# A change to a kernel

A Trainium2 kernel in raw Bass. Each change is traced through the code before it is run; then its result is given, and at the end why.

## The inputs

From the reference program:

~~~python
D_MODEL = 1024
BATCH = 1
SEQ = 512
DEPTH = 1
GRID_W = 64
CTX_LEN = 256
D_MIX = D_MODEL
C_CONV = D_MIX // 2
CONV_K = 31
N_HEADS = 8
QK_NOPE = 64
QK_ROPE = 32
V_DIM = 64
Q_LORA = 384
KV_LORA = 256
D_FF = 2816
FFN_K = 3
Q_BLOCK = 128
ROPE_THETA = 10000.0
LN_EPS = 1e-5
ALPHA = (2 * DEPTH) ** 0.25
BETA = (8 * DEPTH) ** -0.25
D_IN = 2 * C_CONV + Q_LORA + KV_LORA + QK_ROPE
SOFTMAX_SCALE = (QK_NOPE + QK_ROPE) ** -0.5
F32 = jnp.float32
RMS_EPS = 1e-6
N_ATTN_HEADS = 8
ATTN_HEAD_DIM = 64
ATTN_W = N_ATTN_HEADS * ATTN_HEAD_DIM
IDX_HEADS = 16
IDX_DIM = 32
IDX_Q = IDX_HEADS * IDX_DIM
TOPK_MAX = 256
Q_BLOCK_2 = 64
N_BUCKETS = 32
MAX_DISTANCE = 128
RWKV_HEADS = 8
RWKV_HEAD = 64
RWKV_W = RWKV_HEADS * RWKV_HEAD
DECAY_LORA = 64
ICLR_LORA = 64
GATE_LORA = 128
RWKV_IN = 3 * RWKV_W + DECAY_LORA + ICLR_LORA + GATE_LORA
GN_EPS = 64e-5
RWKV_START = 3 * ATTN_W + IDX_Q + IDX_DIM + IDX_HEADS
N_IN = RWKV_START + RWKV_IN + 2 * D_MODEL
N_EXPERTS = 64
N_GROUPS = 8
def setup_inputs(seed=0):
    out = dict(first_inputs(seed))
    for name, value in second_inputs(seed + 1).items():
        if name != "x":
            out[name + "_2"] = value
    return out
def setup_inputs(seed=0):
    import zlib
    import numpy as np
    out = dict(_drawn_inputs(seed))
    spreads = {}
    factors = {'conv_dw_b': 3.715,
     'conv_ln_b': 4.115,
     'q_norm_g': 5.28,
     'kv_norm_g': 3.186,
     'norm1_g_2': 3.768,
     'k_k_2': 64.0,
     'k_a_2': 5.123,
     'lnx_g_2': 36.528,
     'lnx_b_2': 44.16,
     'final_g_2': 7.494,
     'conv_ln_g': 2.814,
     'rel_bias_2': 5.876,
     'decay_up_2': 4.434,
     'norm2_g_2': 8.0,
     'router_bias_2': 7.524}
    for name, (base, spread) in spreads.items():
        noise = np.random.default_rng([zlib.crc32(name.encode()), seed]).standard_normal(out[name].shape)
        drawn = base * np.exp(spread * noise) if base else spread * noise
        out[name] = jnp.asarray(drawn.astype(out[name].dtype))
    for name, factor in factors.items():
        out[name] = (out[name] * factor).astype(out[name].dtype)
    return out
~~~

## The kernel

This version passes the check below. Parts that the changes do not touch are left out, as marked.

~~~python
from contextlib import ExitStack
import numpy as np
import concourse.bass as bass
from concourse import mybir
F32 = mybir.dt.float32
I32 = mybir.dt.int32
U32 = mybir.dt.uint32
ALU = mybir.AluOpType
ACT = mybir.ActivationFunctionType
AX = mybir.AxisListType
P = 128
D = 1024
KD = D // P
T = 512
NT = T // P
CTX = 256
NCT = CTX // P
# ... lines 18 to 21 left out
HEADS, QK_NOPE, QK_ROPE, V_DIM = 8, 64, 32, 64
# ... lines 23 to 35 left out
    at = 0
# ... lines 37 to 50 left out
        self.sem, self.n = ctx.enter_context(nc.semaphore(name)), 0
    def by(self, instruction, step=1):
        instruction.then_inc(self.sem, step)
        self.n += step
        return self.n
def link(engine, instruction, signal):
    engine.wait_ge(signal.sem, signal.by(instruction))
class Program:
    pass
class Memory:
# ... lines 61 to 64 left out
        for i, (at, size) in enumerate(self.free):
# ... lines 66 to 77 left out
    def release(self, *names):
        for name in names:
            at, n, _ = self.place[name]
            self.free.append((at, n))
        merged = []
        for at, n in sorted(x for x in self.free if x[1]):
            if merged and merged[-1][0] + merged[-1][1] == at:
                merged[-1] = (merged[-1][0], merged[-1][1] + n)
            else:
                merged.append((at, n))
        self.free = merged
def setup(nc, ctx, dram):
    K = Program()
    K.dram = dram
    arena = ctx.enter_context(nc.sbuf_tensor("arena", [P, ARENA], F32))
    K.memory = Memory(arena, ARENA)
    K.dma_signal = lambda name: Signal(nc, ctx, name)
    sb = K.buffer = K.memory.buffer
    K.flag = lambda name: Signal(nc, ctx, name)
    K.ident = sb("ident", [P, P])
    K.ones = sb("ones", [P, P])
    K.cols = sb("cols", [P, NCOLS])
    K.ws = sb("ws", [P, 2, WS_COLS])
    K.mod = sb("mod", [P, MOD, 2])
    K.fold = sb("fold", [P, 8, KD])
    K.res = sb("res", [P, NT, D])
    K.row = sb("row", [P, 4, D])
    K.stats = sb("stats", [P, 6, 2, 6])
    K.mv = sb("mv", [P, 6, 2])
    K.rstd = sb("rstd", [P, 6])
    K.psum = ctx.enter_context(nc.psum_tensor("psum", [P, 8 * 512], F32))
    K.bank = [K.psum[:, 512 * i:512 * i + 512] for i in range(8)]
    K.ws_landed = [K.flag(f"ws_landed{i}") for i in range(2)]
    K.ws_issued = 0
    K.ws_freed = []
    K.ws_taken = 0
    K.act_step = K.flag("act_step")
    K.dve_step = K.flag("dve_step")
    K.pool_step = K.flag("pool_step")
    K.rows_landed = K.flag("rows_landed")
    return K
def new_signals(nc, K):
    K.past, K.past_owner = K.own, K.owner
    K.own, K.owner = [], ExitStack()
    K.ws_freed = [None] * len(K.ws_freed)
# ... lines 123 to 125 left out
    K.flag = signal
# ... lines 127 to 133 left out
def col(K, name, i=0, n=1):
    return K.cols[:, COLS[name] + i:COLS[name] + i + n]
def stream(K, sp, src):
    n = K.ws_issued
    if n >= 2 and K.ws_freed[n - 2]:
        sp.wait_ge(*K.ws_freed[n - 2])
    K.ws_landed[n % 2].by(sp.dma_start(K.ws[:, n % 2, 0:src.shape[1]], src), 16)
    K.ws_issued += 1
# ... lines 142 to 153 left out
def take(K, pe):
    n = K.ws_taken
    pe.wait_ge(K.ws_landed[n % 2].sem, 16 * (n // 2 + 1))
    K.ws_taken += 1
    return K.ws[:, n % 2, :]
# ... lines 159 to 162 left out
def free(K, signal, value=None):
# ... lines 164 to 179 left out
        last = pe.matmul(out[:, 2 * (4 * n + c):2 * (4 * n + c) + 2], rows[:, P * c:P * c + P], sel, start=True, stop=True)
    return last
def phase_modulate(nc, K, ctx):
    d, sb = K.dram, K.buffer
    K.h1 = K.buffer("h1", [P, KD, KEYS])
    K.stage = sb("ada_w_stage", [P, 4, WS_COLS])
    K.part = sb("ada_part", [P, 2, 512])
    cx = sb("cx", [P, NCT, D])
    K.vec, K.vec2, K.sel = sb("ada_vec", [P, KD, 32]), sb("ada_vec2", [P, KD, 32]), sb("ada_sel", [P, 2])
    K.sel_rows = sb("ada_sel_rows", [P, P])
    small = K.flag("small_landed")
    xin = [K.flag(f"x_landed{j}") for j in range(NT + NCT)]
    K.ada_in = [K.flag(f"ada_landed{i}") for i in range(4)]
# ... lines 193 to 203 left out
    with nc.Block() as block:
        @block.tensor
        def _(pe):
            def turn(n):
# ... lines 208 to 210 left out
                src, tiles = ((cx, NCT), (K.res, NT))[part]
# ... lines 212 to 254 left out
        def _(act):
            act.wait_ge(small.sem, 32)
# ... lines 257 to 289 left out
        def _(dve):
            dve.wait_ge(small.sem, 32)
            link(dve, dve.tensor_reduce(K.sel[:, :], K.ident[:, :].rearrange("p (j r) -> p r j", j=4)[:, 0:2, :], AX.X, ALU.add), K.dve_step)
            sel_done.by(dve.tensor_copy(K.sel_rows[:, :], K.sel[:, 0:1].to_broadcast([P, P])))
            tiles = [K.res[:, t, :] for t in range(NT)] + [cx[:, t, :] for t in range(NCT)]
# ... lines 295 to 302 left out
            for half in range(2):
                ks = slice(4 * half, 4 * half + 4)
# ... lines 305 to 315 left out
        self.K, self.conv = K, K.row[:, 2:4, :].rearrange("p a n -> p (a n)").rearrange("p (k t) -> p k t", k=4)
        self.next, self.last, self.left = [0] * 4, [None] * 4, 4 * CONV_K
    def more(self, dve, count, blocks):
        K, conv = self.K, self.conv
# ... lines 320 to 333 left out
    sb = K.buffer
    K.vpad = sb("vpad", [P, 4, T + 2 * PAD])
    K.cq = sb("cq", [P, KQ, T])
    K.ckv = sb("ckv", [P, KKV, KEYS])
    K.kr = sb("kr", [P, KEYS])
    K.rope = sb("rope", [P, 2, T])
# ... lines 340 to 349 left out
    K.tap = K.flag("conv_tap")
    K.taps = Taps(K)
# ... lines 352 to 501 left out
def phase_mix(nc, K, ctx):
    d = K.dram
    sb = K.buffer
    K.cat = sb("cat", [P, KD, T])
# ... lines 506 to 513 left out
    sig = K.flag
# ... lines 515 to 517 left out
    s_mm, mx, ex, pn = sig("scores"), sig("row_max"), sig("probs"), sig("probs_scaled")
# ... lines 519 to 535 left out
    UNITS, PAIRS = NT * HEADS, NT * HEADS // 2
    S = [K.psum[:, 1024 * i:1024 * i + KEYS] for i in range(2)]
    PT = K.psum[:, 2048:2048 + KEYS]
    MEAN = 19
    with nc.Block() as block:
        @block.tensor
        def _(pe):
# ... lines 543 to 563 left out
            def scores(n):
                qt, h = divmod(n, HEADS)
# ... lines 566 to 609 left out
        def _(act):
# ... lines 611 to 621 left out
            def exps(n):
                act.wait_ge(mx.sem, n + 1)
# ... lines 624 to 631 left out
            def output(p):
                qt, c = divmod(p, 4)
# ... lines 634 to 720 left out
def project_tokens(K, pe, lhs, tiles, per, mm, after, used, early, spare=None):
# ... lines 722 to 741 left out
        last = products(NT - 1, 1, range(per * tile, per * tile + per))
# ... lines 743 to 755 left out
        last = pe.transpose(K.psum[:, D * t + P * k:D * t + P * k + P], src[:, t, P * k:P * k + P], K.ident[:, :])
# ... lines 757 to 762 left out
KH = KD // 2
LO, HI = slice(0, EARLY), slice(EARLY, T)
def mix_tokens(K, dve, pair, mixed):
    lo, hi = slice(P * pair, P * pair + P), slice(EARLY + P * pair, EARLY + P * pair + P)
    b11, b12, b21, b22 = K.h[:, 0:KH, lo], K.h[:, 0:KH, hi], K.h[:, KH:KD, lo], K.h[:, KH:KD, hi]
    t1, t2, t4 = (x[:, :, lo] for x in K.h_mixed)
# ... lines 769 to 794 left out
        last = pe.matmul(out, w[:, k, :], x[:, k, :], start=(k == 0), stop=(k == KH - 1))
# ... lines 796 to 808 left out
    d, sb, sig = K.dram, K.buffer, K.flag
    K.h = sb("h", [P, KD, T])
    gated = sb("gated", [P, D])
    K.hmid = sb("hmid", [P, NF + 2, T])
    K.taps, K.taps_in = sb("ffn_taps", [P, NF, 8]), sig("taps_landed")
    K.h_mixed = [sb(f"h_mixed{i}", [P, KH, EARLY]) for i in range(3)]
    K.mixed, K.w_mixed, K.first_mm = sig("tokens_mixed"), sig("weights_mixed"), sig("up_first_summed")
    K.quarter_sets = (0, 1536)
# ... lines 817 to 868 left out
def down_products(K, pe, t, n, w, first=False, last=False):
# ... lines 870 to 875 left out
def phase_ffn_up(nc, K, ctx):
    d, sb, sig = K.dram, K.buffer, K.flag
    FIRST = 4
    aw = sb("ada2_stage", [P, 2, WS_COLS])
    K.arow = sb("arow", [P, 4, D])
# ... lines 881 to 885 left out
    at = K.ws_taken
# ... lines 887 to 893 left out
    with nc.Block() as block:
        @block.tensor
        def _(pe):
# ... lines 897 to 904 left out
            t1, t2, t4 = K.h_mixed
# ... lines 906 to 1065 left out
def phase_ffn_down(nc, K, ctx):
    d, sb, sig = K.dram, K.buffer, K.flag
# ... lines 1068 to 1076 left out
    with nc.Block() as block:
        @block.tensor
        def _(pe):
# ... lines 1080 to 1087 left out
            for t in range(NT):
                order = (3, 4, 2, 5) if t == NT - 1 else (2, 5, 3, 4)
                for n in order:
                    if t == 0 and n in (3, 4):
                        late[n] = take(K, pe).rearrange("p (k n) -> p k n", k=per)
# ... lines 1093 to 1111 left out
        def _(sp):
            early_in.by(sp.dma_start(spare[:, 0:per * D], d["w_down"][2]), 16)
            early_in.by(sp.dma_start(spare[:, per * D:], d["w_down"][5][:, 0:(NF - 5 * per) * D]), 16)
            for n in (3, 4):
                stream(K, sp, d["w_down"][n])
            spilled.by(sp.dma_start(d["mod_rows"], K.arow[0:1, :, :]), 16)
            sp.wait_ge(spilled.sem, 16)
            stream(K, sp, d["w_in2"][0])
            stream(K, sp, d["w_in2"][1])
# ... lines 1121 to 1126 left out
        def _(dve):
            for t in range(NT):
# ... lines 1129 to 1137 left out
                link(dve, dve.scalar_tensor_tensor(out=x, in0=x, scalar=K.mv[:, t, 0:1], in1=K.row[:, 1, :], op0=ALU.subtract, op1=ALU.mult), K.dve_step)
# ... lines 1139 to 1156 left out
    K.rows_expected = K.rows_landed.n
    K.memory.release("gated2", "z", "hmid", "w_down_early", "arow")
ZQ, ZK, ZIQ, ZIK, ZR, ZKK, ZV, ZWA, ZG, ZIW = 0, 4, 8, 12, 13, 17, 21, 25, 26, 27
NZ = 28
TOE = 640
def phase_in2(nc, K, ctx):
    d, sb, sig = K.dram, K.buffer, K.flag
    K.sga = sb("gates_a", [P, KD, T])
    K.z = sb("z2", [P, NZ, T])
    K.gw = sb("gate_w", [P, 2, KD * P])
    K.gw_in = [sig("gate_w_landed0"), sig("gate_w_landed1")]
    K.v2 = sb("v2", [P, NT, T])
    K.toe = sb("toe", [P, HEADS, T])
# ... lines 1170 to 1174 left out
    K.quarter_sets = (2048, 0)
    UNITS = NZ // 2 - 2
    sums = sb("in2_sums", [P, 2, 3 * KH * P])
    t1, t2, t3, t4 = (K.sga[:, 2 * i:2 * i + 2, :].rearrange("p a t -> p (a t)").rearrange("p (k t) -> p k t", k=KH) for i in range(4))
    at = K.ws_taken + 1
# ... lines 1180 to 1185 left out
    K.toe_dma = toe_dma
    filled = sig("expert_out_filled")
    v_bank = [K.bank[7], K.bank[3], K.bank[4], K.bank[5]]
    with nc.Block() as block:
        @block.tensor
        def _(pe):
            w = take(K, pe).rearrange("p (k m) -> p k m", k=KD)
# ... lines 1193 to 1197 left out
            for n in range(UNITS):
                if n % 2 == 0:
                    take(K, pe)
# ... lines 1201 to 1217 left out
                sixth_mm.by(product(pe, p6, total[:, 1], t2))
                product(pe, p5, total[:, 0], t1)
                third_mm.by(product(pe, p13, total[:, 2], K.h[:, KH:KD, HI]))
            w = take(K, pe).rearrange("p (k m) -> p k m", k=KD)
            for t in range(NT):
                if t == 0:
                    pe.wait_ge(plain_out[1].sem, 2)
                if t == 2:
                    pe.wait_ge(join4.sem, UNITS - 1)
# ... lines 1227 to 1231 left out
            pe.wait_ge(join4.sem, UNITS)
# ... lines 1233 to 1235 left out
        def _(sp):
# ... lines 1237 to 1241 left out
            for n in range(2, 7):
                stream(K, sp, d["w_in2"][n])
                fill(3)
            stream(K, sp, d["w_v2"])
# ... lines 1246 to 1250 left out
        def _(act):
            for b in (0, 2):
                act.wait_ge(plain.sem, b + 1)
                plain_out[0].by(act.activation(K.z[:, b, :], K.bank[b], ACT.Copy))
            for n in range(UNITS):
                act.wait_ge(first_mm.sem, n + 1)
                first_out.by(act.activation(rows(n)[:, 1, HI], quarters(K, n)[5], ACT.Copy))
            for t in range(NT):
                act.wait_ge(v_mm.sem, t + 1)
                v_out.by(act.activation(K.v2[:, t, :], v_bank[t], ACT.Copy))
            act.wait_ge(toe_mm.sem, 1)
            act.activation(line[:, 0:512], K.bank[0][0:HEADS, :], ACT.Copy)
            toe_sb.by(act.activation(line[:, 512:TOE], K.bank[1][0:HEADS, 0:TOE - 512], ACT.Copy))
        @block.vector
        def _(dve):
            b11, b12, b21, b22 = K.h[:, 0:KH, LO], K.h[:, 0:KH, HI], K.h[:, KH:KD, LO], K.h[:, KH:KD, HI]
            link(dve, dve.tensor_tensor(t1, b12, b11, ALU.subtract), mixed)
            mixed.by(dve.tensor_tensor(t3, b22, b12, ALU.subtract))
            link(dve, dve.tensor_tensor(t2, b22, t1, ALU.subtract), mixed)
            mixed.by(dve.tensor_tensor(t4, b21, t2, ALU.subtract))
# ... lines 1271 to 1275 left out
            for n in range(UNITS + 1):
# ... lines 1277 to 1281 left out
                if n + 1 < UNITS:
# ... lines 1283 to 1285 left out
                if n < UNITS:
# ... lines 1287 to 1296 left out
            toe_dma.by(pool.dma_start(d["toe_line"], line[:, :]), 16)
            pool.wait_ge(toe_dma.sem, 16)
    K.memory.release("relb", "hot", "toe_line", "in2_sums")
# ... lines 1300 to 1305 stand in the diff
    HALVES = IDX_HEADS // 2
    dots = K.ws[:, 0, :].rearrange("p (r j t) -> p r j t", r=4, j=2)
    ga_mm, ga_out = sig("gate_a_summed"), sig("gate_a_out")
    left = K.ws[:, 1, 0:T]
# ... lines 1310 to 1321 stand in the diff
    s_mm, lg, mx, ex, pn = sig("scores_2"), sig("logits_2"), sig("row_max_2"), sig("probs_2"), sig("probs_normed")
    t_pe, t_sb, pv, o_sb = sig("probs_turned_2"), sig("probsT_out_2"), sig("pv_summed_2"), sig("att_out_2")
    PAIRS = HEADS // 2
    UNITS = NT * PAIRS
    keys = lambda qt: P * (qt + 1)
    banks2 = lambda b, w: K.psum[:, 512 * b:512 * b + 1024].rearrange("p (h n) -> p h n", h=2)[:, :, 0:w]
    with nc.Block() as block:
        @block.tensor
        def _(pe):
            for t in range(NT):
                last = pe.transpose(K.bank[7][:, P * t:P * t + P], K.z[:, ZIW, P * t:P * t + P], K.ident[:, :])
            iw_mm.by(last)
            def index_dots(m):
                qt, g, a = 1 + m // HALVES, m % HALVES // 2, 64 * (m % 2)
                if m >= 3:
                    pe.wait_ge(ix_act.sem, m - 2)
                for j in range(2):
                    rows = slice(a + IDX_DIM * j, a + IDX_DIM * j + IDX_DIM)
                    last = pe.matmul(K.bank[2 * (m % 3) + j][:, 0:keys(qt)], K.z[rows, ZIQ + g, P * qt:P * qt + P],
                                     K.z[rows, ZIK, 0:keys(qt)], start=True, stop=True)
                ix_mm.by(last)
            def gate(m, ks):
                if ks[0] == 0:
# ... lines 1345 to 1347 left out
                    if m >= 2:
                        pe.wait_ge(ga_out.sem, m)
                for k in ks:
                    last = pe.matmul(K.bank[6 if m == 0 else 7], K.gw[:, m % 2, P * k:P * k + P], K.h[:, k, :], start=(k == 0), stop=(k == KD - 1))
                if ks[-1] == KD - 1:
                    ga_mm.by(last)
            pieces = 0
            for m in range(3 * HALVES):
# ... lines 1356 to 1359 left out
            pe.wait_ge(ix_act.sem, 3 * HALVES)
            def scores(n):
                qt, p = divmod(n, PAIRS)
                if n >= 2:
                    pe.wait_ge(lg.sem, n - 1)
                for h in range(2):
                    a = 64 * h
                    last = pe.matmul(K.bank[2 * (n % 2) + h][:, 0:keys(qt)], K.z[a:a + 64, ZQ + p, P * qt:P * qt + P],
                                     K.z[a:a + 64, ZK + p, 0:keys(qt)], start=True, stop=True)
                s_mm.by(last)
            def turn(n):
                qt = n // PAIRS
# ... lines 1372 to 1375 left out
                for h in range(2):
                    for k in range(qt + 1):
                        last = pe.matmul(K.bank[4 + h][:, P * k:P * k + P], prob[:, n % 2, h, P * k:P * k + P], shares[:, n % 2, h, :], start=True, stop=True)
                t_pe.by(last)
            def weigh(n):
                qt, p = divmod(n, PAIRS)
                pe.wait_ge(t_sb.sem, n + 1)
                if n == 0:
                    pe.wait_ge(ga_out.sem, 1)
                if p == 0 and qt:
                    pe.wait_ge(o_sb.sem, qt)
                for k in range(qt + 1):
                    for h in range(2):
                        a, c = 64 * h, 64 * (2 * p + h)
# ... lines 1390 to 1395 stand in the diff
                if n < UNITS - PAIRS:
                    gate(2 + n // 2, tuple(range(KD // 2)) if n % 2 == 0 else tuple(range(KD // 2, KD)))
                if 2 <= n <= UNITS + 1:
# ... lines 1399 to 1404 stand in the diff
            iw_out.by(act.activation(iw[:, :, :].rearrange("p t h -> p (t h)"), K.bank[7], ACT.Copy, scale=(IDX_HEADS * IDX_DIM) ** -0.5))
            for m in range(3 * HALVES):
                w = keys(1 + m // HALVES)
                act.wait_ge(ix_mm.sem, m + 1)
                if m >= 4:
                    act.wait_ge(ix_add.sem, 2 * (m - 3))
                ix_act.by(act.activation(dots[:, m % 4, :, 0:w], banks2(2 * (m % 3), w), ACT.Relu))
            for m in range(2):
                act.wait_ge(ga_mm.sem, m + 1)
                ga_out.by(act.activation(K.sga[:, m, :], K.bank[6 + m], ACT.Sigmoid))
            def exps(n):
                w = keys(n // PAIRS)
                act.wait_ge(mx.sem, n + 1)
# ... lines 1418 to 1422 left out
            def turned(n):
                w = keys(n // PAIRS)
                act.wait_ge(t_pe.sem, n + 1)
                if n >= 2:
                    act.wait_ge(pv.sem, n - 1)
                t_sb.by(act.activation(probT[:, n % 2, :].rearrange("p (h t) -> p h t", h=2)[:, :, 0:w], banks2(4, w), ACT.Copy))
# ... lines 1429 to 1434 stand in the diff
                if n < UNITS:
                    exps(n)
                if n >= 2:
                    turned(n - 2)
# ... lines 1439 to 1450 stand in the diff
                                      d["toe_line"].rearrange("h t -> (h t)").partition_broadcast(P)), 16)
            pool.wait_ge(K.toe_dma.sem, 32)
            src = d["toe_wide"][P - 1:P - 1 + P * (HEADS * TOE - 1)].rearrange("(p n) -> p n", p=P)
            for h in range(HEADS):
                K.toe_dma.by(pool.dma_start(K.toe[:, h, :], src[:, TOE * h:TOE * h + T]), 16)
            for qt in range(1, NT):
                pool.wait_ge(ix_add.sem, IDX_HEADS * qt)
                b = masked[qt - 1][:, P * qt:P * qt + P]
                diag.by(pool.affine_select(out=b, in_=b, compare_op=ALU.is_ge, fill=NEG, base=0, pattern=[[-1, P]], channel_multiplier=1))
            for n in range(UNITS):
# ... lines 1461 to 1466 left out
        def _(dve):
            dve.wait_ge(iw_out.sem, 1)
            for qt in range(1, NT):
                w, score = keys(qt), masked[qt - 1]
                for h in range(IDX_HEADS):
                    m = HALVES * (qt - 1) + h // 2
                    x = dots[:, m % 4, h % 2, 0:w]
                    dve.wait_ge(ix_act.sem, m + 1)
                    if h == 0:
                        ix_add.by(dve.tensor_scalar(score[:, :], x, iw[:, qt, 0:1], None, ALU.mult))
                    else:
                        dve.wait_ge(ix_add.sem, ix_add.n)
                        ix_add.by(dve.scalar_tensor_tensor(out=score[:, :], in0=x, scalar=iw[:, qt, h:h + 1],
                                                           in1=score[:, :], op0=ALU.mult, op1=ALU.add))
            def take_top(qt, r):
                w, score = keys(qt), masked[qt - 1]
                if r == 0:
                    dve.wait_ge(diag.sem, qt)
                src = left[:, 0:w] if r else score[:, :]
                link(dve, dve.max(top[:, :], src), K.dve_step)
                link(dve, dve.match_replace(left[:, 0:w], top[:, :], src, TAKEN), K.dve_step)
# ... lines 1488 to 1493 stand in the diff
                w = keys(qt)
                x = logit[:, n % 2, :, 0:w]
# ... lines 1496 to 1498 left out
                link(dve, dve.scalar_tensor_tensor(out=x, in0=banks2(2 * (n % 2), w), scalar=ATT_SCALE, in1=K.toe[:, 2 * p:2 * p + 2, T - w:T],
                                                   op0=ALU.mult, op1=ALU.add), lg)
                if qt:
                    link(dve, dve.tensor_tensor(x, x, masked[qt - 1][:, :].unsqueeze(1).to_broadcast([P, 2, w]), ALU.add), K.dve_step)
                mx.by(dve.tensor_reduce(nmax[:, 2 * n:2 * n + 2], x, AX.X, ALU.max, negate=True))
# ... lines 1504 to 1506 left out
            for n in range(UNITS + 1):
                if n < UNITS:
# ... lines 1509 to 1518 stand in the diff
DECAY = float(np.exp(-0.5))
M_D, M_F, M_DT, M_S, M_I, M_BLOCK = range(6)
def phase_recur(nc, K, ctx):
    d, sb, sig = K.dram, K.buffer, K.flag
    s = sig
    row = K.row[:, :, :].rearrange("p a n -> p (a n)")
# ... lines 1525 to 1531 stand in the diff
    sg, av, cs, pe_ = (tile(0), tile(11)), (tile(1), tile(12)), (tile(2), second[:, 0, :]), (tile(5), second[:, 1, :])
# ... lines 1533 to 1544 stand in the diff
    ksq, ss_mm, floored, nrm, made = s("k_squared"), s("k_squares_summed"), s("k_squares_floored"), s("k_norm"), s("chunk_operands")
    bo_in, bo_mm = s("bonus_in"), s("bonus_summed")
    EARLY_R = 3
# ... lines 1548 to 1560 stand in the diff
            def lora(c):
                if c == 0:
                    pe.wait_ge(tanh.sem, 2)
# ... lines 1564 to 1566 left out
                pe.matmul(K.bank[0], ups[:, 0, P * c:P * c + P], xw, start=True, stop=True)
                lo_mm.by(pe.matmul(K.bank[1], ups[:, 1, P * c:P * c + P], xw, start=True, stop=True))
            def gate(c):
                if c == 0:
                    pe.wait_ge(gsig.sem, 1)
                else:
                    pe.wait_ge(g_out.sem, c)
                g_mm.by(pe.matmul(K.bank[2], ups[:, 2, P * c:P * c + P], K.z[:, ZG, :], start=True, stop=True))
# ... lines 1575 to 1588 stand in the diff
                pe.wait_ge(ksq.sem, c + 1)
                if c == 2:
# ... lines 1591 to 1598 stand in the diff
                        pe.wait_ge(floored.sem, 4)
                    lora(c + 1)
                if c:
# ... lines 1602 to 1619 stand in the diff
                lo_a.by(act.activation(av[c % 2], K.bank[1], ACT.Sigmoid, bias=col(K, "iclr_a0_2", c)))
            def gate_out(c):
                act.wait_ge(g_mm.sem, c + 1)
                act.wait_ge(made.sem, c + 1)
                g_out.by(act.activation(zk[:, c, :], K.bank[2], ACT.Copy))
            def gate_r_out(m):
                act.wait_ge(gr_mm.sem, m + 1)
                gr_sb.by(act.activation(gr[:, m, :], K.bank[5 + m % 3], ACT.Sigmoid))
            rates(0)
# ... lines 1629 to 1636 stand in the diff
            for c in range(4):
                act.wait_ge(cumul.sem, c + 1)
                act.activation(ar[:, c, 1, :], cs[c % 2], ACT.Exp, scale=-DECAY).then_inc(expd.sem, 1)
                act.activation(bk[:, c, 1, :], cs[c % 2], ACT.Exp, scale=DECAY).then_inc(expd.sem, 1)
                act.wait_ge(cmin.sem, c + 1)
# ... lines 1642 to 1671 stand in the diff
                        floored.by(dve.tensor_scalar(bk[:, c, 0, :], norm_bank[c], 1e-24, None, ALU.max))
            dve.wait_ge(K.dve_step.sem, K.dve_step.n)
            dve.wait_ge(shifted.sem, 14)
            link(dve, dve.memset(starts, 1.0), K.dve_step)
            link(dve, dve.memset(starts.rearrange("p (c t) -> p c t", c=NCH)[:, :, 0:1], 0.0), K.dve_step)
            def decay(c):
                dve.wait_ge(lo_w.sem, c + 1)
                link(dve, dve.tensor_tensor_scan(cs[c % 2], starts, sg[c % 2], 0.0, ALU.mult, ALU.add), cumul)
                link(dve, dve.tensor_tensor(pe_[c % 2], cs[c % 2], sg[c % 2], ALU.subtract), cmin)
            decay(0)
            dve.wait_ge(nrm.sem, 2)
            for c in range(4):
                key, a = bk[:, c, 0, :], av[c % 2]
                link(dve, dve.scalar_tensor_tensor(out=key, in0=zk[:, c, :], scalar=col(K, "k_k_2", c), in1=key, op0=ALU.mult, op1=ALU.mult), K.dve_step)
                dve.wait_ge(lo_a.sem, c + 1)
                link(dve, dve.tensor_scalar(t1, a, col(K, "k_a_2", c), small[:, 14 + c:15 + c], ALU.mult, ALU.add), K.dve_step)
                link(dve, dve.tensor_tensor(zk[:, c, :], zk[:, c, :], t1, ALU.mult), K.dve_step)
                link(dve, dve.scalar_tensor_tensor(out=t1, in0=zr[:, c, :], scalar=col(K, "r_k_2", c), in1=zk[:, c, :], op0=ALU.mult, op1=ALU.mult), bo_in)
# ... lines 1690 to 1700 left out
    K.memory.release("small_r", "second_r")
    names = ("D", "D'", "F", "D2", "D2'", "D4", "D4'", "D8'", "Q", "Q'", "N", "N'", "N2'")
    inv = {name: low[:, 512 * i:512 * i + 512] for i, name in enumerate(names)}
# ... lines 1704 to 1731 left out
    adds = [i for i, x in enumerate(steps) if x[3]]
    gb_mm, mh_mm = s("gb_products"), s("mixed_products")
    copies = [i for i, x in enumerate(steps) if not x[3]]
# ... lines 1735 to 1744 left out
    with nc.Block() as block:
        @block.tensor
        def _(pe):
# ... lines 1748 to 1754 left out
            def small(h, q, bank, at, left, i, right, j):
                rows, out = slice(64 * h, 64 * h + 64), slice(64 * i, 64 * i + 64)
                return pe.matmul(K.bank[bank + h][out, at + 64 * q:at + 64 * q + 64], left[rows, q, 0, now.start + 64 * i:now.start + 64 * i + 64],
                                 right[rows, q, 0, now.start + 64 * j:now.start + 64 * j + 64], start=True, stop=True)
            for c in range(NCH):
# ... lines 1760 to 1765 left out
                for left, right, at in ((bk, ar, 0), (ar, bk, 256)):
                    for q in range(4):
                        for i in range(2):
                            for h in range(2):
                                last = small(h, q, D_BANK, at, left, i, right, i)
# ... lines 1771 to 1782 left out
                for i, (left, right, _, _) in enumerate(steps):
                    for g in range(2):
                        if i >= 2:
                            after_step(pe, c, i - 2, g)
                        for name in (left, right):
                            if name is not None and maker(name, i) is not None:
                                after_step(pe, c, maker(name, i), g)
                        if "Q" in (left, right) and maker("Q", i) is None:
                            pe.wait_ge(q_out.sem, c + 1)
                        if "F" in (left, right):
                            pe.wait_ge(f_out.sem, c + 1)
                        for h in range(4):
                            for rows in (slice(0, 64), slice(64, P)):
                                at = slice(256 * g + 64 * h, 256 * g + 64 * h + 64)
                                out, a = step_bank(i, g)[rows, 64 * h:64 * h + 64], inv[left][rows, at]
# ... lines 1798 to 1809 left out
                    if i == CROSS_AFTER:
                        pe.wait_ge(mh_out.sem, 2 * c + 1)
                        for q in range(4):
                            for h in range(2):
                                last = small(h, q, CROSS_BANK, 0, ar, 1, bk, 0)
# ... lines 1815 to 1863 left out
        def _(sp):
            K.attn_in.by(sp.dma_start(K.h[:, :, :].rearrange("p k t -> p (k t)"), d["w_attn_br"]), 16)
        @block.scalar
        def _(act):
            for c in range(NCH):
                for j in range(3):
                    act.wait_ge(tr_pe.sem, 3 * c + j + 1)
                    tr_out.by(act.activation(tm[:, j, :], K.bank[j], ACT.Copy))
                for n, i in enumerate(copies):
                    for g in range(2):
                        act.wait_ge(st_mm.sem, 2 * (len(steps) * c + i) + g + 1)
                        st_act.by(act.activation(inv[steps[i][2]][:, 256 * g:256 * g + 256], step_bank(i, g)[:, 0:256], ACT.Copy))
                    if i == CROSS_AFTER + 1:
                        act.wait_ge(cross_mm.sem, c + 1)
                        cross_out.by(act.activation(eight(cross[64:P, :]), two(CROSS_BANK)[64:P, :].rearrange("p (h v q t) -> p h v q t", h=2, v=2, q=4)[:, :, 0], ACT.Copy))
                act.wait_ge(x_mm.sem, 2 * c + 2)
                x_out[1].by(act.activation(xu[:, 0, 256:512], K.bank[X_BANKS[1]][:, 0:256], ACT.Copy))
# ... lines 1881 to 1889 left out
        def _(pool):
# ... lines 1891 to 1896 left out
            pool.wait_ge(gr_out.sem, gr_out.n)
            zero.by(pool.memset(tt[64:P, :, 0:64], 0.0))
        @block.vector
        def _(dve):
            dve.wait_ge(gr_out.sem, gr_out.n)
# ... lines 1902 to 1955 left out
def phase_branches(nc, K, ctx):
    d, sb, sig = K.dram, K.buffer, K.flag
    sga, arow = K.sga, K.row
# ... lines 1959 to 1962 left out
    K.h2 = sb("h2", [P, NT, D])
    K.route_in = [sb("router_w", [P, KD, EXPERTS]), sb("router_bias", [P, EXPERTS]), sb("route_const", [P, RC_N]), sb("tri", [P, P])]
# ... lines 1965 to 1984 left out
    with nc.Block() as block:
        @block.tensor
        def _(pe):
            pe.wait_ge(K.attn_in.sem, 16)
# ... lines 1989 to 2108 left out
EXPERTS, GROUPS, TOP_GROUPS, TOP = 64, 8, 4, 8
# ... lines 2110 to 2117 left out
def phase_route(nc, K, ctx):
    d, sb, sig = K.dram, K.buffer, K.flag
    w_r, bias, const, tri = K.route_in
    K.shared = sb("shared", [P, NT, D])
    K.weight, slot_f = sb("weight", [P, NT, TOP]), sb("slot_f", [P, NT, TOP])
    K.slot = sb("slot", [P, NT * TOP]).bitcast(U32)
    K.table = sb("block_table", [1, BLOCKS + 8]).bitcast(I32)
    K.tok = sb("block_tokens", [P, BLOCKS + 8]).bitcast(U32)
    K.source = sb("lane_sources", [P, LANES * LANE]).bitcast(U32)
# ... lines 2127 to 2131 left out
    top, tot = sb("r_top", [P, NT, TOP]), sb("r_tot", [P, NT])
# ... lines 2133 to 2143 left out
    K.weigh_in = (tmp, slot_f, sc, eq)
# ... lines 2145 to 2151 left out
    K.steps_at = steps_at
# ... lines 2153 to 2365 left out
def phase_experts(nc, K, ctx):
    d, sb, sig = K.dram, K.buffer, K.flag
# ... lines 2368 to 2385 left out
    def steps(engine, step, last=None):
# ... lines 2387 to 2402 left out
        at = s + off
# ... lines 2404 to 2419 left out
    with nc.Block() as block:
# ... lines 2421 to 2450 left out
        def _(act):
            def move_out(i, s):
                blocks_done(act, down_mm, i, s, -1)
                landed(act, out_dma, i, s, -1 - U)
                act.activation(out[:, (s - 1) % U, 0:512], K.bank[5], ACT.Copy).then_inc(out_act.sem, 1)
            def step(i, s):
# ... lines 2457 to 2462 left out
                act.activation(ht[:, s, :], K.bank[7][:, 0:E_FF], ACT.Copy).then_inc(ht_out.sem, 1)
# ... lines 2464 to 2546 left out
    K.memory.release("slot_f", "r_score", "r_tmp", "r_eq", "e_gu", "e_down", "e_x", "e_xt", "e_g", "e_h", "e_ht", "e_out", "e_rows", "e_weight_rows", "e_wait_for")
def phase_combine(nc, K, ctx):
    d, sb, sig = K.dram, K.buffer, K.flag
# ... lines 2550 to 2625 left out
        K = setup(nc, ctx, d)
        K.own, K.owner = [], ExitStack()
# ... lines 2628 to 2670 left out
def lay_out(**inputs):
# ... lines 2672 to 2713 left out
    last = NF % 4
# ... lines 2715 to 2718 left out
    q, k, v, iq, ik, iw, r, kk, vv, wd, ad, gd, ga, gr = (w[:, x:y] for x, y in zip(cut[:-1], cut[1:]))
# ... lines 2720 to 2759 left out
~~~

## The check

Each version is built for the chip and then run in the instruction-level simulator with its race detector on. The run must end, and the outputs must be finite and agree with the reference within bounds. A version can fail by a data race, a semaphore race, a deadlock, NaN or inf, wrong values, a read of memory that it has not written, or a refusal by the build. The simulator fills memory that was never written with NaN and refuses most reads of bytes that still belong to an earlier tile.

## Change 1, to the kernel above

~~~diff
--- before.py
+++ after.py
@@ -1300,6 +1300,16 @@
 TOPK, IDX_HEADS, IDX_DIM = min(256, T // 4), 16, 32
 NEG, TAKEN = -3.0e38, -3.3e38
 ATT_SCALE = 64 ** -0.5
+SHIFTS = [12, 13] + list(range(4, 8)) + list(range(4)) + list(range(8, 12))
+SHIFTED = 6
+def shift_tokens(K, dve, at, t):
+    n = SHIFTS[at]
+    x = K.z[:, ZR + n, :]
+    link(dve, dve.tensor_tensor(t[:, 0:T - 1], x[:, 0:T - 1], x[:, 1:T], ALU.subtract), K.dve_step)
+    dve.tensor_scalar(x[:, 0:1], x[:, 0:1], K.small[:, n:n + 1], None, ALU.mult).then_inc(K.dve_step.sem, 1)
+    K.dve_step.n += 1
+    K.shifted.by(dve.scalar_tensor_tensor(out=x[:, 1:T], in0=t[:, 0:T - 1], scalar=col(K, "tshift_mu_2", n), in1=x[:, 1:T],
+                                          op0=ALU.mult, op1=ALU.add))
 def phase_sparse(nc, K, ctx):
     d, sb, sig = K.dram, K.buffer, K.flag
     K.att2 = sb("att2", [P, 4, T])
@@ -1310,12 +1320,17 @@
     probT = K.ws[:, 1, 2 * T:2 * T + 2048].rearrange("p (a n) -> p a n", a=2)
     pair_rows = K.row[:, :, :].rearrange("p a n -> p (a n)").rearrange("p (v r h t) -> p v r h t", v=2, r=2, h=2)
     logit, prob = pair_rows[:, 0], pair_rows[:, 1]
-    iw = sb("iw", [P, NT, P])
-    masked = [sb(f"masked{qt}", [P, P * (qt + 1)]) for qt in range(1, NT)]
+    K.masks = sb("masks", [P, 6, P])
+    iw = K.masks[:, 0:NT, :]
+    masked = [K.masks[:, NT:NT + 2, :].rearrange("p a t -> p (a t)")] + [sb(f"masked{qt}", [P, P * (qt + 1)]) for qt in range(2, NT)]
     top = sb("top", [P, 8])
     nmax, rsum = sb("nmax2", [P, 32]), sb("rsum2", [P, 32])
     shares = sb("shares2", [P, 2, 2, P])
     inverted = sig("sums_inverted")
+    K.small = sb("small_r", [P, 18])
+    K.masks_in, K.shifted, K.inv_mu = sig("masks_landed"), sig("shifted"), sig("inv_mu")
+    K.gr_mm, gr_raw = sig("gate_r_summed"), sig("gate_r_raw_out")
+    K.gr_rows = [K.z[:, ZIQ + 3, :], K.z[:, ZIK, :], K.z[:, ZIW, :]]
     iw_mm, iw_out = sig("iw_turned"), sig("iw_out")
     ix_mm, ix_act, ix_add, diag = sig("dots_summed"), sig("dots_relu"), sig("score_added"), sig("score_causal")
     cut = sig("top_taken")
@@ -1390,6 +1405,16 @@
                         last = pe.matmul(K.bank[6][a:a + 64, P * p:P * p + P], K.v2[:, k, c:c + 64],
                                          probT[:, n % 2, 512 * h + P * k:512 * h + P * k + P], start=(k == 0), stop=(k == qt))
                 pv.by(last)
+            def gate_r(m, ks):
+                if m == 0 and ks[0] == 0:
+                    K.gr_tile = take(K, pe).rearrange("p (k m) -> p k m", k=KD)
+                    pe.wait_ge(ga_out.sem, KD)
+                if m and ks[0] == 0:
+                    pe.wait_ge(gr_raw.sem, m)
+                for k in ks:
+                    last = pe.matmul(K.bank[7], K.gr_tile[:, k, P * m:P * m + P], K.h[:, k, :], start=(k == 0), stop=(k == KD - 1))
+                if ks[-1] == KD - 1:
+                    K.gr_mm.by(last)
             for n in range(UNITS + 3):
                 if n < UNITS:
                     scores(n)
@@ -1399,6 +1424,8 @@
                     turn(n - 2)
                 if n >= 3:
                     weigh(n - 3)
+                if UNITS - PAIRS <= n < UNITS + 2:
+                    gate_r((n - UNITS + PAIRS) // 2, tuple(range(KD // 2)) if n % 2 == 0 else tuple(range(KD // 2, KD)))
         @block.scalar
         def _(act):
             act.wait_ge(iw_mm.sem, 1)
@@ -1429,6 +1456,9 @@
             def output(qt):
                 act.wait_ge(pv.sem, PAIRS * (qt + 1))
                 o_sb.by(act.activation(K.att2[:, :, P * qt:P * qt + P], K.bank[6].rearrange("p (c q) -> p c q", c=4), ACT.Copy))
+            def gate_r_raw(m):
+                act.wait_ge(K.gr_mm.sem, m + 1)
+                gr_raw.by(act.activation(K.gr_rows[m], K.bank[7], ACT.Copy))
             for n in range(UNITS + 2):
                 if n >= PAIRS + 3 and n % PAIRS == 3:
                     output(n // PAIRS - 1)
@@ -1439,12 +1469,22 @@
                 if n < UNITS - PAIRS and n % 2:
                     act.wait_ge(ga_mm.sem, 3 + n // 2)
                     ga_out.by(act.activation(K.sga[:, 2 + n // 2, :], K.bank[7], ACT.Copy))
+                if n in (UNITS - PAIRS + 2, UNITS - PAIRS + 4):
+                    gate_r_raw((n - UNITS + PAIRS) // 2 - 1)
             output(NT - 1)
+            gate_r_raw(2)
         @block.sync
         def _(sp):
             for m in range(2, KD):
                 sp.wait_ge(ga_mm.sem, m - 1)
                 K.gw_in[m % 2].by(sp.dma_start(K.gw[:, m % 2, :], d["w_gate_a"][m]), 16)
+                if m == 3:
+                    sp.wait_ge(ix_mm.sem, 3 * HALVES)
+                    K.masks_in.by(sp.dma_start(K.z[:, ZIQ:ZIQ + 3, :], d["ups"]), 16)
+                    sp.wait_ge(ix_add.sem, 3 * IDX_HEADS)
+                    stream(K, sp, d["w_gate_r"][0])
+            sp.wait_ge(mx.sem, 2 * PAIRS)
+            K.masks_in.by(sp.dma_start(K.masks[:, :, :], d["masks"]), 16)
         @block.gpsimd
         def _(pool):
             K.toe_dma.by(pool.dma_start(d["toe_wide"][0:P * HEADS * TOE].rearrange("(p n) -> p n", p=P),
@@ -1488,6 +1528,8 @@
                 if r == TOPK // 8 - 1:
                     link(dve, dve.tensor_tensor(score[:, :], left[:, 0:w], score[:, :], ALU.is_equal), K.dve_step)
                     link(dve, dve.tensor_scalar(score[:, :], score[:, :], -1.0e30, None, ALU.mult), cut)
+            link(dve, dve.tensor_scalar(K.small[:, 0:14], col(K, "tshift_mu_2", 0, 14), -1.0, 1.0, ALU.mult, ALU.add), K.inv_mu)
+            link(dve, dve.tensor_scalar(K.small[:, 14:18], col(K, "k_a_2", 0, 4), -1.0, 1.0, ALU.mult, ALU.add), K.inv_mu)
             dve.wait_ge(K.toe_dma.sem, 16 * (2 + HEADS))
             def logits(n):
                 qt, p = divmod(n, PAIRS)
@@ -1509,10 +1551,17 @@
                     logits(n)
                 if n:
                     norm(n - 1)
+                if n in (UNITS - PAIRS + 1, UNITS - PAIRS + 2):
+                    if K.shifted.n:
+                        dve.wait_ge(K.shifted.sem, K.shifted.n)
+                    shift_tokens(K, dve, n - (UNITS - PAIRS + 1), left)
                 if n < UNITS - PAIRS:
                     for r in range(4 * (n % PAIRS), 4 * (n % PAIRS) + 4):
                         take_top(1 + n // PAIRS, r)
-    K.memory.release("iw", "masked1", "masked2", "masked3", "top", "nmax2", "rsum2", "shares2", "v2", "toe", "gate_w")
+            for at in range(2, SHIFTED):
+                dve.wait_ge(K.shifted.sem, K.shifted.n)
+                shift_tokens(K, dve, at, left)
+    K.memory.release("masked2", "masked3", "top", "nmax2", "rsum2", "shares2", "v2", "toe", "gate_w")
 C = P
 NCH = T // C
 SUB = 16
@@ -1525,7 +1574,7 @@
     ar = sb("ar", [P, 4, 2, T])
     bk = sb("bk", [P, 4, 2, T])
     low = K.z[:, 0:13, :].rearrange("p a t -> p (a t)")
-    masks = sb("masks", [P, 6, P])
+    masks = K.masks
     ups = K.z[:, 8:11, :]
     tile = lambda i: low[:, T * i:T * i + T]
     second = sb("second_r", [P, 2, T])
@@ -1533,12 +1582,12 @@
     t1, t2, starts, xw = tile(3), tile(4), tile(6), tile(7)
     norm_bank = [K.bank[b] for b in (3, 4, 0, 1)]
     gr = row.rearrange("p (m t) -> p m t", m=KD)
-    gr_mm, gr_sb, gr_out, K.attn_in = s("gate_r_summed"), s("gate_r_out"), K.dma_signal("gate_r_in_dram"), K.dma_signal("attn_branch_landed")
-    SHIFTS = [12, 13] + list(range(4, 8)) + list(range(4)) + list(range(8, 12))
-    small = sb("small_r", [P, 18])
+    gr_mm, gr_sb, gr_out, K.attn_in = K.gr_mm, s("gate_r_out"), K.dma_signal("gate_r_in_dram"), K.dma_signal("attn_branch_landed")
+    small = K.small
     pc = sb("pc", [P, 4, NCH])
     zr, zk, zv = K.z[:, ZR:ZR + 4, :], K.z[:, ZKK:ZKK + 4, :], K.z[:, ZV:ZV + 4, :]
-    masks_in, shifted, inv_mu = s("masks_landed"), s("shifted"), s("inv_mu")
+    masks_in, shifted = K.masks_in, K.shifted
+    gr_row = lambda m: K.gr_rows[m] if m < len(K.gr_rows) else gr[:, m, :]
     tanh, lo_mm, lo_a, lo_w = s("tanh_done"), s("lora_summed"), s("lora_a_out"), s("lora_w_out")
     gsig, g_mm, g_out = s("gate_sigmoid"), s("gate_summed"), s("gate_out")
     cumul, cmin, expd = s("decay_cumulated"), s("decay_before"), s("decay_exps")
@@ -1548,13 +1597,10 @@
     with nc.Block() as block:
         @block.sync
         def _(sp):
-            masks_in.by(sp.dma_start(masks[:, :, :], d["masks"]), 16)
-            masks_in.by(sp.dma_start(ups[:, :, :], d["ups"]), 16)
-            stream(K, sp, d["w_gate_r"][0])
             stream(K, sp, d["w_gate_r"][1])
             for m in range(KD):
                 sp.wait_ge(gr_sb.sem, m + 1)
-                gr_out.by(sp.dma_start(d["gate_r"][:, m, :], gr[:, m, :]), 16)
+                gr_out.by(sp.dma_start(d["gate_r"][:, m, :], gr_row(m)), 16)
         @block.tensor
         def _(pe):
             pe.wait_ge(masks_in.sem, 32)
@@ -1575,14 +1621,14 @@
             def gate_r(m):
                 if m % 4 == 0:
                     tiles.append(take(K, pe).rearrange("p (k m) -> p k m", k=KD))
-                if m >= 3:
+                if m >= EARLY_R + 3:
                     pe.wait_ge(gr_sb.sem, m - 2)
                 for k in range(KD):
                     last = pe.matmul(K.bank[5 + m % 3], tiles[-1][:, k, P * (m % 4):P * (m % 4) + P], K.h[:, k, :], start=(k == 0), stop=(k == KD - 1))
                 gr_mm.by(last)
                 if m % 4 == 3:
                     free(K, gr_mm)
-            tiles = []
+            tiles = [K.gr_tile]
             lora(0)
             gate(0)
             for c in range(4):
@@ -1591,8 +1637,7 @@
                     pe.wait_ge(lo_w.sem, 1)
                     pe.wait_ge(lo_a.sem, 1)
                 ss_mm.by(pe.matmul(norm_bank[c], masks[:, M_BLOCK, :], ar[:, c, 0, :], start=True, stop=True))
-            for m in range(EARLY_R):
-                gate_r(m)
+            gate_r(EARLY_R)
             for c in range(4):
                 if c < 3:
                     if c == 0:
@@ -1602,18 +1647,17 @@
                     gate(c)
                 pe.wait_ge(bo_in.sem, c + 1)
                 bo_mm.by(pe.matmul(K.bank[4], masks[:, M_BLOCK, :], t1, start=True, stop=True))
-                gate_r(EARLY_R + c)
-            for m in range(EARLY_R + 4, KD):
-                gate_r(m)
+                gate_r(EARLY_R + 1 + c)
         @block.scalar
         def _(act):
-            act.activation(K.sga[:, 2:KD, :], K.sga[:, 2:KD, :], ACT.Sigmoid)
             act.wait_ge(shifted.sem, 2)
             act.activation(xw[0:64, :], K.z[0:64, ZWA, :], ACT.Tanh).then_inc(tanh.sem, 1)
             tanh.by(act.activation(xw[64:P, :], K.z[64:P, ZWA, :], ACT.Copy))
             gsig.by(act.activation(K.z[:, ZG, :], K.z[:, ZG, :], ACT.Sigmoid))
             def rates(c):
                 act.wait_ge(lo_mm.sem, c + 1)
+                if c == 1:
+                    act.wait_ge(gr_out.sem, 16 * len(K.gr_rows))
                 if c >= 2:
                     act.wait_ge(made.sem, c - 1)
                 lo_w.by(act.activation(sg[c % 2], K.bank[0], ACT.Sigmoid, bias=col(K, "decay_w0_2", c)))
@@ -1629,8 +1673,9 @@
             for c in range(4):
                 act.wait_ge(shifted.sem, 3 + c)
                 ksq.by(act.activation(ar[:, c, 0, :], zk[:, c, :], ACT.Square, scale=col(K, "k_k_2", c)))
-            for m in range(EARLY_R - 2):
-                gate_r_out(m)
+            for row_m in K.gr_rows:
+                gr_sb.by(act.activation(row_m, row_m, ACT.Sigmoid))
+            act.activation(K.sga[:, 2:KD, :], K.sga[:, 2:KD, :], ACT.Sigmoid)
             act.wait_ge(floored.sem, 4)
             link(act, act.activation(bk[:, :, 0, :], bk[:, :, 0, :], ACT.Ln), nrm)
             nrm.by(act.activation(bk[:, :, 0, :], bk[:, :, 0, :], ACT.Exp, scale=-0.5))
@@ -1642,30 +1687,18 @@
                 act.activation(ar[:, c, 0, :], pe_[c % 2], ACT.Exp, scale=-DECAY).then_inc(expd.sem, 1)
                 if c < 3:
                     rates(c + 1)
-                if c == 0:
-                    for m in range(EARLY_R - 2, EARLY_R):
-                        gate_r_out(m)
                 if c:
                     gate_out(c - 1)
-                    gate_r_out(EARLY_R + c - 1)
+                gate_r_out(EARLY_R + c)
             gate_out(3)
-            for m in range(EARLY_R + 3, KD):
-                gate_r_out(m)
+            gate_r_out(KD - 1)
         @block.gpsimd
         def _(pool):
             pass
         @block.vector
         def _(dve):
-            link(dve, dve.tensor_scalar(small[:, 0:14], col(K, "tshift_mu_2", 0, 14), -1.0, 1.0, ALU.mult, ALU.add), inv_mu)
-            link(dve, dve.tensor_scalar(small[:, 14:18], col(K, "k_a_2", 0, 4), -1.0, 1.0, ALU.mult, ALU.add), inv_mu)
-            for at, n in enumerate(SHIFTS):
-                x = K.z[:, ZR + n, :]
-                t = (t1, t2)[n % 2]
-                link(dve, dve.tensor_tensor(t[:, 0:T - 1], x[:, 0:T - 1], x[:, 1:T], ALU.subtract), K.dve_step)
-                dve.tensor_scalar(x[:, 0:1], x[:, 0:1], small[:, n:n + 1], None, ALU.mult).then_inc(K.dve_step.sem, 1)
-                K.dve_step.n += 1
-                shifted.by(dve.scalar_tensor_tensor(out=x[:, 1:T], in0=t[:, 0:T - 1], scalar=col(K, "tshift_mu_2", n), in1=x[:, 1:T],
-                                                    op0=ALU.mult, op1=ALU.add))
+            for at in range(SHIFTED, len(SHIFTS)):
+                shift_tokens(K, dve, at, (t1, t2)[at % 2])
                 if at == 9:
                     for c in range(4):
                         dve.wait_ge(ss_mm.sem, c + 1)
~~~

### Trace

1. Hunks, in order.
- `SHIFTS`, `SHIFTED = 6` and `shift_tokens` become module level. They touch `K.z[:, ZR + n]`, `K.small`, `K.shifted`, `dve_step`.
- Sparse buffers: `K.masks` [P,6,128] now holds `iw` (blocks 0-3) and masked1 (blocks 4-5). `K.small`, five signals and `K.gr_rows` (z rows 11, 12, 27) are new here.
- Sparse PE: `gate_r` for m = 0..2 into bank 7, with a `take`.
- Sparse ACT: `gate_r_raw` copies bank 7 to `gr_rows`.
- Sparse SP: the DMAs of `ups`, `w_gate_r[0]` and `masks` move here.
- Sparse DVE: inverse mu, and shifts 0..5 with `left` as scratch.
- Release list: `iw` and `masked1` go.
- Recur: `masks`, `small` and signals are taken from K; SP loses three DMAs; PE starts at m = 3; ACT adds in-place sigmoids and a `gr_out` wait; DVE shifts only 6..13.

2. Layout. ZIQ=8, ZIK=12, ZR=13, ZKK=17, ZWA=25, ZG=26, ZIW=27. `SHIFTS[0:6]` = 12,13,4,5,6,7 gives z rows 25, 26, 17..20. No printed sparse instruction reads those rows, so shifting them early disturbs nothing printed.

3. Is `K.small` written before its read? `link(... K.small[:, 0:14] ...)` comes before the `logits` loop on DVE and waits for itself. The shifts run at n = 13, 14 and after the loop.

4. Scratch `left`. `take_top` uses it for n < 12, each use under a `link`. Shift 0 at n = 13 writes it. Shift 1 first does `dve.wait_ge(K.shifted.sem, K.shifted.n)` with value 1, so the previous reader is done. Shifts 2..5 wait for 2..5. `probT` begins at column 2T of the same slot, so there is no overlap with columns 0..T.

5. Does the `ups` DMA overwrite z[8:11] while index dots read it? SP does `sp.wait_ge(ix_mm.sem, 3 * HALVES)` = 24, and the index loop has exactly 24 trips with one `ix_mm` each. The last read is complete by then.

6. `stream(K, sp, d["w_gate_r"][0])` waits for `ix_add` 48, that is 3 x 16 DVE operations, all readers of `dots` in slot 0. This fits if the tile index is even; the earlier streams that fix its parity are partly left out. The two tiles of `w_gate_r` go to opposite slots, and the second is still issued in recur.

7. Does SP stall the gates by waiting there? The gw[1] DMA for m = 3 is issued before the wait. m = 4 needs `ga_mm` 3 anyway, which gate 2 supplies at PE n = 0, 1. The index dots and adds precede that and need only gates 0 and 1 along the way. No cycle.

8. The `masks` DMA overwrites `iw` and masked1. `iw` is last read by `ix_add` 48, already awaited on SP. masked1 is read by `logits` at n = 4..7; each read is linked before `mx` n+1, so `sp.wait_ge(mx.sem, 2 * PAIRS)` = 8 covers the last. The pool select and `take_top(1, ..)` come earlier through `diag` and DVE order. Masked1's width 256 equals `keys(1)`.

9. Bank 7. PE n = 12 waits `ga_out` 8: two sigmoids plus copies at ACT n = 1,3,..,11 make 8. m = 0 runs at n = 12, 13; m = 1 at 14, 15 after `gr_raw` 1; m = 2 at 16, 17 after `gr_raw` 2. ACT copies m = 0 at n = 14, m = 1 at n = 16, m = 2 at the end. Each copy waits `gr_mm` m+1. No access of bank 7 overlaps another, and the accumulating halves share it with nothing, since `weigh` uses bank 6.

10. Deadlock in sparse? ACT n = 14 needs `mx` 15 and `t_pe` 13; PE issues `scores(14)` and `turn(12)` before it blocks in `gate_r(1)`. ACT n = 16 needs `t_pe` 15 from `turn(14)`, also ahead of `gate_r(2)`. ACT n = 15 calls `output(2)`, needing `pv` 12 from `weigh(11)` at PE n = 14, ahead of the gate too. It drains.

11. Writes to `gr_rows`. z[11] and z[12] were read by index dots, z[27] by the first transposes. All precede the gate matmuls on PE, and MATMULs complete in program order by the Trainium skill's TensorE page, so `gr_mm` closes the reads.

12. Recur ACT: in-place sigmoids raise `gr_sb` to 1..3, SP stores those rows. `sg[1]` = tile(11) and `av[1]` = tile(12) are overwritten by `rates(1)`. Could the store still be reading? `act.wait_ge(gr_out.sem, 16 * len(K.gr_rows))` = 48. The DMA page warns that a later DMA's increments can fill a shared count; the fourth store needs `gr_sb` 4, raised by `gate_r_out(3)` after `rates(1)` on ACT. So 48 means exactly those three.

13. Recur banks. m = 3,4,5,6,7 use 5,6,7,5,6. m = 6 waits `gr_sb` 4 (row 3 out), m = 7 waits 5. `gr_mm` continues from 3, so `gate_r_out(m)` at m+1 is right. `tiles = [K.gr_tile]` serves m = 3; m = 4 takes the second tile.

14. Recur order. ACT c = 1 wants `gr_mm` 5 (PE c = 0), c = 2 wants 6, c = 3 wants 7 from `gate_r(6)`, whose `gr_sb` 4 came at ACT c = 0. PE `gate(2)` and `gate(3)` wait `g_out` 2 and 3 from ACT c = 2 and 3, each issued before ACT needs the following gate. No cycle in the printed lines.

15. Removed waits. PE keeps `masks_in` 32, now fed by both moved DMAs; the full total means both landed. ACT waits `shifted` 2 and 3+c up to 6, all raised in sparse. DVE still waits 14 = 6 + 8. The sigmoid of `sga[:, 2:KD]` merely moves on ACT, and nothing printed in this block reads it.

16. Do flags made in sparse survive into recur? `new_signals` keeps `K.past`, and what it does with it is left out. `K.gw_in` is made with `sig` in `phase_in2` and incremented in `phase_sparse`, so a flag does cross one phase function there.

17. Space. `iw` 512 plus masked1 256 equals `masks` 768; sparse grows by `small_r`, which has 18 columns. Recur allocates neither again. Placement cannot be totalled from the printed lines.

18. Weighing. Every printed hazard has an ordering line. The riskiest new access is `rates(1)` overwriting z[11] and z[12] under their stores, closed by the `gr_out` 48 wait. What remains is the unprinted handling of signals across phases, slot parity and arena fragmentation. The forecast is that it passes.

Verdict before the run: it passes the check (chance of passing: 79 in 100).

### Result

The version passed the check. It also gave the right result on a Trainium2 chip.

## Why change 1 passed

A near version failed with a data race:

~~~text
RaceCondition: Single-core race (core 0)
WRITE(arena) without proper synchronization with prior op READ(arena) which is DVE instruction #1020, but this WRITE is only synchronized with DVE instructions through #1018.
[cut]
~~~

From that version to this one:

~~~diff
--- before.py
+++ after.py
@@ -1553,4 +1553,6 @@
                     norm(n - 1)
                 if n in (UNITS - PAIRS + 1, UNITS - PAIRS + 2):
+                    if K.shifted.n:
+                        dve.wait_ge(K.shifted.sem, K.shifted.n)
                     shift_tokens(K, dve, n - (UNITS - PAIRS + 1), left)
                 if n < UNITS - PAIRS:
@@ -1558,4 +1560,5 @@
                         take_top(1 + n // PAIRS, r)
             for at in range(2, SHIFTED):
+                dve.wait_ge(K.shifted.sem, K.shifted.n)
                 shift_tokens(K, dve, at, left)
     K.memory.release("masked2", "masked3", "top", "nmax2", "rsum2", "shares2", "v2", "toe", "gate_w")
~~~

The version passed the simulator check and gave the right result on the chip. The place most likely to break is the single scratch `left`. In `shift_tokens` the `scalar_tensor_tensor` reads `t` and raises `K.shifted`, but nothing inside the function waits for it. The next call's first instruction writes `t` again.

The line that keeps it right is `dve.wait_ge(K.shifted.sem, K.shifted.n)`: value 1 before shift 1, then 2 to 5 before shifts 2 to 5. Those two waits are all that the near version lacks.

Its message fits: a write to `arena` after DVE read #1020, ordered only through #1018. Likely #1018 is the linked `tensor_tensor`, then come the `tensor_scalar` and the `scalar_tensor_tensor`, #1020, and the write is the next call's `tensor_tensor`. The message does not name the writer; the trailing loop is likely, since only there do shifts that use `left` follow each other directly.

The rule comes from the message: the checker wants a wait between a DVE read and a later DVE write of the same bytes. The Vector page measures only same-engine read-after-write. The near version on a chip: not run.

The earlier kernel alternated `t = (t1, t2)[n % 2]`, so the next shift's `link` covered the read before reuse. Recur still alternates by `at % 2`.

The trace in hindsight. The forecast was right. Step 4 decided it: it followed `left` from shift to shift and closed it with the waits on `K.shifted` at 1 and then 2 to 5, which are exactly the lines the near version lacks. Step 18 ranked `rates(1)` under its stores as the riskiest access; that is a real hazard, closed by the wait for 48.

Steps 6, 16 and 17 rested on left-out lines: slot parity of the streams, what `new_signals` does with earlier flags, and arena placement. The pass settles these for this version, as far as the check reaches.

To carry over. When a change replaces two alternating scratch buffers by one, check that each rewrite comes after a wait on the signal of the last instruction that read the scratch or of a later compute instruction of that engine, or after an explicit drain, even when reader and writer are on the same Vector queue.
